# A change to a kernel

A Trainium2 kernel in Tile. Each change is traced through the code before it is run; then its result is given, and at the end why.

## The inputs

From the reference program:

~~~python
D_MODEL = 1024
BATCH = 1
SEQ = 1024
DEPTH = 2
CHUNK = 64
D_MIX = D_MODEL
EPS = 1e-6
LRU_WIDTH = 3 * D_MIX // 8
LRU_HEAD_DIM = 64
LRU_HEADS = LRU_WIDTH // LRU_HEAD_DIM
CONV_WIDTH = 4
LRU_C = 8.0
MLA_HEADS = 6
MLA_NOPE = 64
MLA_ROPE = 32
MLA_V = 64
MLA_WIDTH = MLA_HEADS * MLA_V
Q_RANK = 192
KV_RANK = 128
ROPE_THETA = 10000.0
Q_BLOCK = 128
SGU_WIDTH = D_MIX - LRU_WIDTH - MLA_WIDTH
SGU_GROUPS = 4
SGU_GROUP_DIM = SGU_WIDTH // SGU_GROUPS
SGU_BLOCK = 128
IN_SPLITS = (LRU_WIDTH, LRU_WIDTH,
             Q_RANK, KV_RANK, MLA_ROPE, MLA_WIDTH,
             SGU_WIDTH, SGU_WIDTH, SGU_WIDTH)
D_IN = sum(IN_SPLITS)
kernel_name = "hybrid_rglru_mla_sgu_sandwich"
_drawn_inputs = setup_inputs
def setup_inputs(seed: int = 0) -> dict:
    key = jax.random.key(seed)
    ks = jax.random.split(key, 24)
    f32 = jnp.float32
    def nrm(k, shape, scale):
        return jax.random.normal(k, shape, f32) * scale
    def gain(k, shape):
        return 1.0 + 0.05 * jax.random.normal(k, shape, f32)
    x = jax.random.normal(ks[0], (BATCH, SEQ, D_MODEL), f32)
    offset = jax.random.randint(ks[1], (BATCH, 1), 0, 4096, dtype=jnp.int32)
    positions = (offset + jnp.arange(SEQ, dtype=jnp.int32)[None, :]).astype(jnp.int32)
    a0 = jax.random.uniform(ks[2], (DEPTH, LRU_WIDTH), f32, minval=0.9, maxval=0.999)
    s0 = a0 ** (1.0 / LRU_C)
    lru_lambda = jnp.log(s0) - jnp.log1p(-s0)
    return {
        "x": x,
        "positions": positions,
        "pre_norm_g": gain(ks[3], (DEPTH, D_MODEL)),
        "w_in": nrm(ks[4], (DEPTH, D_MODEL, D_IN), D_MODEL ** -0.5),
        "conv_w": nrm(ks[5], (DEPTH, CONV_WIDTH, LRU_WIDTH), CONV_WIDTH ** -0.5),
        "conv_b": nrm(ks[6], (DEPTH, LRU_WIDTH), 0.02),
        "lru_wa": nrm(ks[7], (DEPTH, LRU_HEADS, LRU_HEAD_DIM, LRU_HEAD_DIM), LRU_HEAD_DIM ** -0.5),
        "lru_ba": nrm(ks[8], (DEPTH, LRU_WIDTH), 0.1),
        "lru_wx": nrm(ks[9], (DEPTH, LRU_HEADS, LRU_HEAD_DIM, LRU_HEAD_DIM), LRU_HEAD_DIM ** -0.5),
        "lru_bx": nrm(ks[10], (DEPTH, LRU_WIDTH), 0.1),
        "lru_lambda": lru_lambda,
        "q_norm_g": gain(ks[11], (DEPTH, Q_RANK)),
        "w_uq": nrm(ks[12], (DEPTH, Q_RANK, MLA_HEADS * (MLA_NOPE + MLA_ROPE)), Q_RANK ** -0.5),
        "kv_norm_g": gain(ks[13], (DEPTH, KV_RANK)),
        "w_ukv": nrm(ks[14], (DEPTH, KV_RANK, MLA_HEADS * (MLA_NOPE + MLA_V)), KV_RANK ** -0.5),
        "sgu_norm_g": gain(ks[15], (DEPTH, SGU_WIDTH)),
        "sgu_norm_b": nrm(ks[16], (DEPTH, SGU_WIDTH), 0.02),
        "sgu_w": nrm(ks[17], (DEPTH, SGU_GROUPS, SGU_BLOCK, SGU_BLOCK), SGU_BLOCK ** -0.5),
        "sgu_b": gain(ks[18], (DEPTH, SGU_GROUPS, SGU_BLOCK)),
        "branch_norm_g": gain(ks[19], (DEPTH, D_MIX)),
        "w_out": nrm(ks[20], (DEPTH, D_MIX, D_MODEL), D_MIX ** -0.5),
        "post_norm_g": gain(ks[21], (DEPTH, D_MODEL)),
    }
def setup_inputs(seed=0):
    import zlib
    import numpy as np
    out = dict(_drawn_inputs(seed))
    spreads = {}
    factors = {'lru_ba': 3.51, 'sgu_norm_g': 3.577, 'sgu_norm_b': 8.0, 'sgu_b': 3.199}
    for name, (base, spread) in spreads.items():
        noise = np.random.default_rng([zlib.crc32(name.encode()), seed]).standard_normal(out[name].shape)
        drawn = base * np.exp(spread * noise) if base else spread * noise
        out[name] = __import__('jax').numpy.asarray(drawn.astype(out[name].dtype))
    for name, factor in factors.items():
        out[name] = (out[name] * factor).astype(out[name].dtype)
    return out
~~~

## The kernel

This version passes the check below. Parts that the changes do not touch are left out, as marked.

~~~python
import numpy as np
import concourse.bass as bass
import concourse.tile as tile
from concourse import mybir
from concourse.masks import make_identity
F32 = mybir.dt.float32
F32R = mybir.dt.float32r
BF16 = mybir.dt.bfloat16
I32 = mybir.dt.int32
AF = mybir.ActivationFunctionType
ALU = mybir.AluOpType
AX = mybir.AxisListType
T = 1024
D = 1024
NT = T // 128
DEPTH = 2
EPS = 1e-6
HEADS = 6
SCALE = float(np.float32(96.0) ** np.float32(-0.5))
C_XA, C_GA, C_LAT, C_GB, C_U, C_V, C_GC = 0, 384, 768, 1120, 1504, 1760, 2016
W_ROWS = (0, 128, 256, 768, 896, 384, 512, 640)
YA, YC, YB = 0, 3, 5
RSQ = -1.0 / 8192
TWO_PI = 2.0 * np.pi
EXP_C = (1.0, 0.5, 1.0 / 6, 1.0 / 24, 1.0 / 120, 1.0 / 720, 1.0 / 5040)
def _cut(value, lowest_bit):
    q = 2.0 ** lowest_bit
    return float(np.floor(value / q) * q)
NR, NF, NH = 33, 7, 3
W_ON_V = (C_U, C_GC)
Q_ON_V = ((0, 0), (0, 1), (1, 1), (4, 0))
Y_ON_V = (2, 4, 5, 6, 8, 9, 13, 14, 16, 19, 20, 21, 23)
WO_ON_V = (1, 4, 5)
EARLY = (20, 22)
class Slots:
    def __init__(self, pool, count, width, dt, name):
        self.free_list = [pool.tile([128, width], dt, name=f"{name}{i}") for i in range(count)]
        self.owner, self.retired = {}, []
    def take(self, shape):
        t = self.free_list.pop(0)
        if len(t.shape) == len(shape) == 3:
            self.owner[id(t)] = (t, t)
            return t
        n = 1
        for d in shape[1:]:
            n *= d
        v = t[:, 0:n]
        if len(shape) == 3:
            v = v.rearrange("p (a b) -> p a b", b=shape[2])
        elif len(shape) == 4:
            v = v.rearrange("p (a b c) -> p a b c", b=shape[2], c=shape[3])
        self.owner[id(v)] = (v, t)
        return v
    def give(self, v):
        t = self.owner.pop(id(v))[1]
        if not any(t is r for r in self.retired):
            self.free_list.append(t)
    def lend(self, t):
        self.retired = [r for r in self.retired if r is not t]
        self.free_list.append(t)
    def retire(self, t):
        self.retired.append(t)
        self.free_list = [r for r in self.free_list if r is not t]
    def idle(self, t):
        return not any(t is o for _, o in self.owner.values())
def trunk_kernel(tc, A, out):
    nc = tc.nc
    keep = tc.keep_in_program_order
    V, S_, G, PE = nc.vector, nc.scalar, nc.gpsimd, nc.tensor
    cst = tc.alloc_tile_pool(name="cst", bufs=1)
    dram = tc.alloc_tile_pool(name="dram", bufs=1, space=bass.MemoryType.DRAM)
    pps = tc.alloc_tile_pool(name="pps", bufs=1, space=bass.MemoryType.PSUM)
    banks = {"P2": [pps.tile([128, 1024], F32, name=f"pw{i}") for i in range(2)],
             "P1": [pps.tile([128, 512], F32, name=f"pa{i}") for i in range(4)]}
    banks["PF"] = [p[:, c:c + 512] for c in (0, 512) for p in banks["P2"]] + banks["P1"][2:]
    banks["PG"] = banks["P1"][0:2]
    banks["PT"] = banks["P1"][0:3]
    banks["PO"] = [banks["P1"][3][:, 0:256], banks["P1"][3][:, 256:512]]
    banks["PL"] = [banks["P2"][0][:, c:c + 512] for c in (0, 512)]
    banks["PM"] = [banks["P2"][1][:, c:c + 512] for c in (0, 512)]
    banks["PH"] = [p[:, c:c + 512] for c in (0, 512) for p in banks["P2"]]
    banks["PU"] = banks["P1"][2:]
    banks["P8"] = banks["PH"] + banks["P1"]
    banks["P0"] = banks["P1"] + banks["PH"]
    banks["PK"] = banks["PG"] + banks["PM"]
    turn = dict.fromkeys(banks, -1)
    def bank(kind):
        turn[kind] = (turn[kind] + 1) % len(banks[kind])
        return banks[kind][turn[kind]]
    ring = cst.tile([128, 48, 8], F32, name="ring")
    ring_at = [0]
    def SM(n):
        ring_at[0] = (ring_at[0] + 1) % 48
        return ring[:, ring_at[0], 0:n]
    def mm3(ps, sh, sl, mh, ml, start, stop):
        PE.matmul(ps, lhsT=sh, rhs=mh, start=start, stop=False)
        PE.matmul(ps, lhsT=sh, rhs=ml, start=False, stop=False)
        PE.matmul(ps, lhsT=sl, rhs=mh, start=False, stop=stop)
    def rsqrt(ms, n, out=None):
        x, y, u = SM(n), SM(n), SM(n)
        V.tensor_scalar(out=x, in0=ms, scalar1=EPS, scalar2=None, op0=ALU.add)
        V.tensor_scalar(out=y.bitcast(I32), in0=x.bitcast(I32), scalar1=-0.5,
                        scalar2=float(0x5F3759DF), op0=ALU.mult, op1=ALU.add)
        for c in (3.0, 12.0, 768.0):
            if n == 1:
                V.scalar_tensor_tensor(out=u, in0=y, scalar=x, in1=y, op0=ALU.mult, op1=ALU.mult)
            else:
                V.tensor_tensor(out=u, in0=y, in1=y, op=ALU.mult)
                V.tensor_tensor(out=u, in0=u, in1=x, op=ALU.mult)
            V.scalar_tensor_tensor(out=y, in0=u, scalar=c, in1=y, op0=ALU.subtract, op1=ALU.mult)
        if out is not None:
            V.tensor_scalar(out=out, in0=y, scalar1=RSQ, scalar2=None, op0=ALU.mult)
        return y
    ident = cst.tile([128, 128], F32, name="ident")
    make_identity(nc, ident)
    ones = cst.tile([128, 1], F32, name="ones")
    V.memset(ones, 1.0)
    Y = cst.tile([128, 8, T], F32, name="Y")
    MQ = cst.tile([128, T], F32, name="MQ")
    par = cst.tile([128, 80], F32, name="par")
    hb = cst.tile([128, 12], F32, name="hb")
    k2 = cst.tile([128, 6], F32, name="k2")
    m2k2 = cst.tile([128, 6], F32, name="m2k2")
    CK = cst.tile([128, NT, 16], F32, name="CK")
    SK = cst.tile([128, NT, 16], F32, name="SK")
    pg = cst.tile([128, DEPTH * 8], F32, name="pg")
    bst = cst.tile([128, NT, 6], F32, name="bst")
    mv = cst.tile([128, NT, 2], F32, name="mv")
    msa, msb, msc, ra, rc, rb = [cst.tile([128, NT], F32, name=s) for s in ("msa", "msb", "msc", "ra", "rc", "rb")]
    tails = cst.tile([128, 3, 4], F32, name="tails")
    rt = cst.tile([128, 2, 64], F32, name="rt")
    RS = Slots(cst, NR, 1024, F32R, "R")
    FS = Slots(cst, NF, 1024, F32, "F")
    HS = Slots(cst, NH, 512, F32, "H")
    YS = Slots(cst, 0, 1024, F32, "Y")
    yrow = [Y[:, r] for r in range(8)]
    yhalf = [Y[:, 2 * i:2 * i + 2, 0:512] for i in range(4)]
    x1_dram = dram.tile([T, D], F32, name="x1")
    def load_x(src, t):
        x = FS.take((128, 2, 512))
        nc.sync.dma_start(out=x, in_=src[t * 128:(t + 1) * 128, :].rearrange("p (a b) -> p a b", b=512))
        return x
    def load_bcast(src):
        g = FS.take((128, 2, 512))
        nc.sync.dma_start(out=g.rearrange("p a b -> p (a b)"), in_=src.partition_broadcast(128))
        V.tensor_scalar(out=g, in0=g, scalar1=RSQ, scalar2=None, op0=ALU.mult)
        return g
    def load_pre_gain():
        st = HS.take((128, 128))
        V.memset(st, 0.0)
        nc.sync.dma_start(out=st[0:DEPTH * 8, :], in_=A["pre_norm_g"].rearrange("l (k p) -> (l k) p", p=128))
        pp = bank("P1")
        PE.transpose(pp[:, 0:128], st, ident)
        V.tensor_copy(pg, pp[:, 0:DEPTH * 8])
        HS.give(st)
    def load_params():
        prow = HS.take((128, 128))
        V.memset(prow, 0.0)
        for r, n, src in (
            (0, 24, A["conv_w"].rearrange("l t (f p) -> (l t f) p", p=128)),
            (24, 6, A["conv_b"].rearrange("l (f p) -> (l f) p", p=128)),
            (30, 6, A["lru_ba"].rearrange("l (f p) -> (l f) p", p=128)),
            (36, 6, A["lru_bx"].rearrange("l (f p) -> (l f) p", p=128)),
            (42, 6, A["lru_lambda"].rearrange("l (f p) -> (l f) p", p=128)),
            (48, 16, A["branch_norm_g"].rearrange("l (f p) -> (l f) p", p=128)),
            (64, 8, A["sgu_b"].rearrange("l g p -> (l g) p")),
            (72, 2, A["q_norm_g"][:, 0:128]),
            (74, 2, A["kv_norm_g"]),
        ):
            nc.sync.dma_start(out=prow[r:r + n, :], in_=src)
        for d in (0, 64):
            nc.sync.dma_start(out=prow[76:78, d:d + 64], in_=A["q_norm_g"][:, 128:192])
        return prow
    def turn_params(prow):
        pp = bank("P1")
        keep(PE.transpose(pp[:, 0:128], prow, ident))
        keep(V.tensor_copy(par, pp[:, 0:80]))
        HS.give(prow)
    def softplus_consts():
        V.tensor_scalar(out=hb, in0=par[:, 30:42], scalar1=0.5, scalar2=None, op0=ALU.mult)
        lam = par[:, 42:48]
        n = 6
        ab, kf, r, p, e, z, w = [SM(n) for _ in range(7)]
        V.tensor_scalar(out=ab, in0=lam, scalar1=-1.0, scalar2=None, op0=ALU.mult)
        V.tensor_tensor(out=ab, in0=ab, in1=lam, op=ALU.min)
        V.tensor_scalar(out=ab, in0=ab, scalar1=-80.0, scalar2=None, op0=ALU.max)
        V.tensor_scalar(out=kf, in0=ab, scalar1=float(1 / np.log(2)), scalar2=None, op0=ALU.mult)
        V.tensor_scalar(out=kf, in0=kf, scalar1=12582912.0, scalar2=None, op0=ALU.add)
        V.tensor_scalar(out=kf, in0=kf, scalar1=-12582912.0, scalar2=None, op0=ALU.add)
        ln2h = _cut(np.log(2), -14)
        V.scalar_tensor_tensor(out=r, in0=kf, scalar=-ln2h, in1=ab, op0=ALU.mult, op1=ALU.add)
        V.scalar_tensor_tensor(out=r, in0=kf, scalar=-float(np.log(2) - ln2h), in1=r, op0=ALU.mult, op1=ALU.add)
        V.tensor_scalar(out=p, in0=r, scalar1=EXP_C[-1], scalar2=None, op0=ALU.mult)
        for c in EXP_C[-2::-1]:
            V.scalar_tensor_tensor(out=p, in0=p, scalar=c, in1=r, op0=ALU.add, op1=ALU.mult)
        V.tensor_scalar(out=p, in0=p, scalar1=1.0, scalar2=None, op0=ALU.add)
        V.tensor_scalar(out=kf, in0=kf, scalar1=127.0, scalar2=None, op0=ALU.add)
        V.tensor_scalar(out=e.bitcast(I32), in0=kf, scalar1=8388608.0, scalar2=None, op0=ALU.mult)
        V.tensor_tensor(out=e, in0=e, in1=p, op=ALU.mult)
        V.tensor_scalar(out=z, in0=e, scalar1=2.0, scalar2=None, op0=ALU.add)
        V.reciprocal(out=z, in_=z)
        V.tensor_tensor(out=z, in0=z, in1=e, op=ALU.mult)
        V.tensor_tensor(out=w, in0=z, in1=z, op=ALU.mult)
        V.tensor_scalar(out=p, in0=w, scalar1=1.0 / 17, scalar2=None, op0=ALU.mult)
        for c in (15, 13, 11, 9, 7, 5, 3):
            V.scalar_tensor_tensor(out=p, in0=p, scalar=1.0 / c, in1=w, op0=ALU.add, op1=ALU.mult)
        V.scalar_tensor_tensor(out=p, in0=p, scalar=1.0, in1=z, op0=ALU.add, op1=ALU.mult)
        V.tensor_scalar(out=k2, in0=lam, scalar1=-1.0, scalar2=0.0, op0=ALU.mult, op1=ALU.max)
        V.scalar_tensor_tensor(out=k2, in0=p, scalar=2.0, in1=k2, op0=ALU.mult, op1=ALU.add)
        V.tensor_scalar(out=k2, in0=k2, scalar1=2.0, scalar2=None, op0=ALU.mult)
        V.tensor_scalar(out=m2k2, in0=k2, scalar1=-2.0, scalar2=None, op0=ALU.mult)
    def rope_tables():
        pos_i = cst.tile([128, NT], I32, name="pos_i")
        nc.sync.dma_start(out=pos_i, in_=A["positions"].rearrange("b (t p) -> p (b t)", p=128),
                          allow_slow_non_contiguous=True)
        frow = cst.tile([128, 16], F32, name="frow")
        nc.sync.dma_start(out=frow, in_=A["inv_freq"].partition_broadcast(128))
        pos = SM(NT)
        keep(V.tensor_copy(pos, pos_i))
        W = FS.take((128, 8, NT * 16))
        ang, q1, q2, t2, r, s2 = [W[:, i].rearrange("p (t f) -> p t f", f=16) for i in range(6)]
        V.tensor_tensor(out=ang, in0=pos.unsqueeze(2).to_broadcast([128, NT, 16]),
                        in1=frow.unsqueeze(1).to_broadcast([128, NT, 16]), op=ALU.mult)
        big, one = TWO_PI * 512, TWO_PI
        c1 = _cut(big, -1)
        c2 = _cut(big - c1, -14)
        c3 = float(big - c1 - c2)
        d1 = _cut(one, -10)
        d2 = _cut(one - d1, -23)
        d3 = float(one - d1 - d2)
        def nearest(dst, src, k):
            V.tensor_scalar(out=dst, in0=src, scalar1=float(k), scalar2=None, op0=ALU.mult)
            V.tensor_scalar(out=dst, in0=dst, scalar1=12582912.0, scalar2=None, op0=ALU.add)
            V.tensor_scalar(out=dst, in0=dst, scalar1=-12582912.0, scalar2=None, op0=ALU.add)
        def axpy(dst, q, c, src):
            V.scalar_tensor_tensor(out=dst, in0=q, scalar=-c, in1=src, op0=ALU.mult, op1=ALU.add)
        nearest(q1, ang, 1 / big)
        axpy(ang, q1, c1, ang)
        V.tensor_scalar(out=t2, in0=q1, scalar1=-c2, scalar2=None, op0=ALU.mult)
        V.tensor_tensor(out=r, in0=ang, in1=t2, op=ALU.add)
        nearest(q2, r, 1 / one)
        axpy(r, q2, d1, ang)
        V.tensor_tensor(out=r, in0=r, in1=t2, op=ALU.add)
        axpy(r, q2, d2, r)
        axpy(r, q1, c3, r)
        axpy(r, q2, d3, r)
        V.tensor_scalar(out=r, in0=r, scalar1=3.1415925, scalar2=-3.1415925, op0=ALU.min, op1=ALU.max)
        S_.activation(SK, r, AF.Sin)
        S_.activation(s2, r, AF.Sin, scale=0.5)
        V.tensor_tensor(out=s2, in0=s2, in1=s2, op=ALU.mult)
        V.tensor_scalar(out=CK, in0=s2, scalar1=-2.0, scalar2=1.0, op0=ALU.mult, op1=ALU.add)
        FS.give(W)
        TQ = FS.take((128, NT, 128))
        V.memset(TQ[:, :, 0:64], SCALE)
        for o, tab, c in ((64, CK, SCALE), (80, CK, SCALE), (96, SK, -SCALE), (112, SK, SCALE)):
            V.tensor_scalar(out=TQ[:, :, o:o + 16], in0=tab, scalar1=c, scalar2=None, op0=ALU.mult)
        for h in range(2):
            ps = bank("PL")
            for t in range(4):
                PE.transpose(ps[:, t * 128:(t + 1) * 128], TQ[:, h * 4 + t, :], ident)
            V.tensor_copy(MQ[:, h * 512:(h + 1) * 512], ps)
        FS.give(TQ)
# ... lines 263 to 275 left out
    def prenorm(xs, ns, order=lambda i: i, eng=None):
        r = row_rsqrt(xs, order=order)
        for i, (x, n) in enumerate(zip(xs, ns)):
            (eng or V).tensor_scalar(out=n, in0=x, scalar1=r[:, i:i + 1], scalar2=RSQ, op0=ALU.mult, op1=ALU.mult)
        return ns
    def turn_pair(l, xn, hT, pair, slots):
        half, o = pair // 2, (pair % 2) * 256
        for kk in range(4):
            ps = bank("P1")
            pv = ps.rearrange("p (k t) -> p k t", k=2)
            for j in range(2):
                for i in range(2):
                    PE.transpose(pv[:, j, i * 128:(i + 1) * 128],
                                 xn[i][:, kk // 2, (2 * (kk % 2) + j) * 128:(2 * (kk % 2) + j + 1) * 128], ident)
            h, lo = hT[half][kk]
# ... lines 291 to 298 left out
    def new_hT():
        return [(RS.take((128, 2, 512)), RS.take((128, 2, 512))) for _ in range(4)]
    def split(src, h, lo, eng=None):
        S_.activation(h, src, AF.Copy)
        (eng or G).tensor_tensor(out=lo, in0=src, in1=h.bitcast(F32), op=ALU.subtract)
    class W:
        def __init__(self, l, c0, n, per, now=True):
            self.n, self.per, self.parts, self.staged, self.eng = n, per, [], [], V if c0 in W_ON_V else G
            for q in range(8 // per):
                st = FS.take((128, per, n))
                nc.sync.dma_start(out=st, in_=A["w_in"][l, q * per * 128:(q + 1) * per * 128, c0:c0 + n]
                                  .rearrange("(k p) c -> p k c", p=128))
                self.staged.append(st)
                if now:
                    self.split()
        def split(self, order=lambda i: i):
            for st in self.staged:
                h, lo = RS.take((128, self.per, self.n)), RS.take((128, self.per, self.n))
                order(S_.activation(h, st, AF.Copy))
                self.eng.tensor_tensor(out=lo, in0=st, in1=h.bitcast(F32), op=ALU.subtract)
                FS.give(st)
                self.parts.append((h, lo))
            self.staged = []
        def __call__(self, k):
            h, lo = self.parts[k // self.per]
            return h[:, k % self.per], lo[:, k % self.per]
        def give(self):
            for p in self.parts:
                for t in p:
                    RS.give(t)
    def feat(ps, hT, w, m, half, ts=slice(0, 512)):
        for k in range(8):
            wh, wl = w(k)
            hh, hl = hT[half][k // 2]
            mm3(ps[:, ts], wh[:, m * 128:(m + 1) * 128], wl[:, m * 128:(m + 1) * 128], hh[:, k % 2, ts],
                hl[:, k % 2, ts], k == 0, k == 7)
    def toks(hT, w, t, n, kind="P1"):
        ps = bank(kind)
        for k in range(8):
            wh, wl = w(k)
            hh, hl = hT[t // 4][k // 2]
            o = (t % 4) * 128
            mm3(ps[:, 0:n], hh[:, k % 2, o:o + 128], hl[:, k % 2, o:o + 128], wh, wl, k == 0, k == 7)
        return ps
    def gate_in(ps, yf, half):
        th = HS.take((128, 512))
        S_.activation(th, ps, AF.Tanh, scale=0.5)
        yv = Y[:, yf, half * 512:(half + 1) * 512]
        V.scalar_tensor_tensor(out=yv, in0=th, scalar=1.0, in1=ps, op0=ALU.add, op1=ALU.mult)
        HS.give(th)
    def load_gates(l):
        st = FS.take((128, 2, 3, 128))
        V.memset(st, 0.0)
        for g, name in enumerate(("lru_wa", "lru_wx")):
            for hh in range(2):
                nc.sync.dma_start(out=st[hh * 64:(hh + 1) * 64, g, :, hh * 64:(hh + 1) * 64],
                                  in_=A[name][l].rearrange("(f e) i j -> e i f j", e=2)[hh])
        h, lo = RS.take((128, 2, 3, 128)), RS.take((128, 2, 3, 128))
        keep(S_.activation(h, st, AF.Copy))
        keep(V.tensor_tensor(out=lo, in0=st, in1=h.bitcast(F32), op=ALU.subtract))
        FS.give(st)
        return h, lo
    def conv(l, f, half, ps, xc):
        c0 = half * 512
        def w(j):
            return par[:, l * 12 + j * 3 + f:l * 12 + j * 3 + f + 1]
        S_.activation(xc[:, c0:c0 + 512], ps, AF.Identity, scale=w(3), bias=par[:, 24 + l * 3 + f:25 + l * 3 + f])
        if half == 0:
            V.tensor_copy(tails[:, f, 0:3], ps[:, 509:512])
        for s in (1, 2, 3):
            o = xc[:, c0 + s:c0 + 512]
            V.scalar_tensor_tensor(out=o, in0=ps[:, 0:512 - s], scalar=w(3 - s), in1=o, op0=ALU.mult, op1=ALU.add)
            if half == 1:
# ... lines 372 to 374 left out
    def lru_steps(l, f, xc, gw):
        c = l * 3 + f
        st = {}
        def parts():
            st["h"], st["l"] = RS.take((128, 1024)), RS.take((128, 1024))
            split(xc, st["h"], st["l"], V)
        def gates(half):
            hs = slice(half * 512, (half + 1) * 512)
            for g in range(2):
                if half == 0:
                    st["t%d" % g] = FS.take((128, 1024))
                ps = bank("PG")
                mm3(ps, gw[0][:, g, f], gw[1][:, g, f], st["h"][:, hs], st["l"][:, hs], True, True)
                S_.activation(st["t%d" % g][:, hs], ps, AF.Tanh, scale=0.5, bias=hb[:, g * 6 + c:g * 6 + c + 1])
            if half == 1:
                RS.give(st["h"])
                RS.give(st["l"])
        def e1():
            st["v"], st["a"] = FS.take((128, 1024)), FS.take((128, 1024))
            S_.activation(st["v"], st["t0"], AF.Tanh, scale=k2[:, c:c + 1], bias=k2[:, c:c + 1])
            S_.activation(st["a"], st["t0"], AF.Exp, scale=m2k2[:, c:c + 1], bias=m2k2[:, c:c + 1])
        def e2():
            a, v, e = st["a"], st["v"], st["t0"]
            V.tensor_scalar(out=a, in0=a, scalar1=1.0, scalar2=None, op0=ALU.add)
            V.scalar_tensor_tensor(out=e, in0=v, scalar=1.0, in1=a, op0=ALU.add, op1=ALU.mult)
        def e3():
            a, v, e = st["a"], st["v"], st["t0"]
            V.scalar_tensor_tensor(out=e, in0=e, scalar=4.0, in1=a, op0=ALU.subtract, op1=ALU.mult)
            V.tensor_scalar(out=a, in0=e, scalar1=-0.5, scalar2=-1.0, op0=ALU.mult, op1=ALU.add)
            S_.activation(v, v, AF.Sqrt)
        def e4():
            e, v, gx = st["t0"], st["v"], st["t1"]
            V.tensor_tensor(out=e, in0=e, in1=v, op=ALU.mult)
            V.scalar_tensor_tensor(out=gx, in0=gx, scalar=1.0, in1=xc, op0=ALU.add, op1=ALU.mult)
            FS.give(v)
            FS.give(xc)
        def e5():
            e, gx = st["t0"], st["t1"]
            V.scalar_tensor_tensor(out=e, in0=e, scalar=-0.25, in1=gx, op0=ALU.mult, op1=ALU.mult)
            V.tensor_tensor_scan(out=gx, data0=st["a"], data1=e, initial=0.0, op0=ALU.mult, op1=ALU.add)
            FS.give(e)
            FS.give(st["a"])
        def e6():
            V.scalar_tensor_tensor(out=Y[:, YA + f, :], in0=st["t1"], scalar=0.5, in1=Y[:, YA + f, :],
                                   op0=ALU.mult, op1=ALU.mult)
            FS.give(st["t1"])
        return [parts, lambda: gates(0), lambda: gates(1), e1, e2, e3, e4, e5, e6]
    pend = []
    def drain(n=1):
        for _ in range(n):
            if pend:
                pend.pop(0)()
    def stats(f0, n, ms, t0, width, eng, kind):
        sq = []
        for j in range(n):
            q = HS.take((128, 512))
            S_.activation(q, Y[:, f0 + j, t0:t0 + 512], AF.Square)
            sq.append(q)
            if j:
                eng.tensor_tensor(out=sq[0], in0=sq[0], in1=q, op=ALU.add)
                HS.give(q)
        ps = bank(kind)
        for i in range(4):
            PE.matmul(ps[:, i:i + 1], lhsT=sq[0][:, i * 128:(i + 1) * 128], rhs=ones,
                      start=True, stop=True)
        HS.give(sq[0])
        V.tensor_scalar(out=ms, in0=ps[:, 0:4],
                        scalar1=1.0 / width, scalar2=None, op0=ALU.mult)
    for r in yrow:
        FS.lend(r)
    load_pre_gain()
    xn = [load_x(A["x"][0], t) for t in range(2)]
    ws = {0: W(0, 0, 256, 4)}
    xn += [load_x(A["x"][0], t) for t in range(2, 4)]
    hT = [new_hT()]
    x4 = [load_x(A["x"][0], t) for t in range(4, NT)]
    ws[1] = W(0, 256, 256, 4, now=False)
    prow = load_params()
    prenorm(xn[:2], xn[:2])
    turn_pair(0, xn[:2], hT, 0, FS)
    prenorm(xn[2:], xn[2:])
    for p in range(2):
        prenorm(x4[2 * p:2 * p + 2], x4[2 * p:2 * p + 2], keep, G)
    turn_pair(0, xn[2:], hT, 1, FS)
    ws[1].split(keep)
    turn_params(prow)
    xn, xs = x4, FS
    for l in range(DEPTH):
        xc, last, gw = {}, [], []
        def group(g, half):
            pss = [bank("PF") for m in range(2)]
            if g == 0:
                for p in range(2):
                    for m in range(2):
                        feat(pss[m], hT, ws[g], m, half, slice(p * 256, (p + 1) * 256))
            for m in range(2):
                f = 2 * g + m
                ps = pss[m]
                if g:
                    feat(ps, hT, ws[g], m, half)
                if f < 3:
                    if half == 0:
                        xc[f] = FS.take((128, 1024))
                    conv(l, f, half, ps, xc[f])
                    if half == 1:
                        steps = lru_steps(l, f, xc[f], gw)
                        pend.extend(steps[:-1])
                        last.append(steps[-1])
                else:
                    gate_in(ps, YA + f - 3, half)
                drain(3)
            if half == 1:
                ws[g].give()
        group(0, 0)
        hT.append(new_hT())
        for p in range(2):
            turn_pair(l, xn[2 * p:2 * p + 2], hT, 2 + p, xs)
        if l:
            for r in yrow[3:]:
                FS.lend(r)
        else:
            for r in yrow[:3]:
                FS.retire(r)
        if l:
            ws[1] = W(l, 256, 256, 4)
        gw.extend(load_gates(l))
        ws[2] = W(l, 512, 256, 4, now=False)
        ws[2].split(*([keep] if l == 0 else []))
        group(1, 0)
        if l == 0:
            softplus_consts()
        group(0, 1)
        group(1, 1)
        w = W(l, C_U, 512, 2)
        group(2, 0)
        group(2, 1)
        pend.extend(last)
        pend.append(lambda: [RS.give(t) for t in gw])
        for r in yrow[3:5]:
            FS.retire(r)
        vg, ug, gg = [], [], []
        def bgain(j):
            return par[:, 48 + l * 8 + j:49 + l * 8 + j]
        sg = HS.take((128, 2, 256))
        nc.sync.dma_start(out=sg[:, 0], in_=A["sgu_norm_g"][l].partition_broadcast(128))
        nc.sync.dma_start(out=sg[:, 1], in_=A["sgu_norm_b"][l].partition_broadcast(128))
        vparts = {}
        def sgu_norm(half):
            r = rsqrt(mv[:, half * 4:half * 4 + 4, 1], 4)
            for i in range(4):
                t = half * 4 + i
                V.tensor_scalar(out=vg[half][:, i], in0=vg[half][:, i], scalar1=mv[:, t, 0:1], scalar2=r[:, i:i + 1],
                                op0=ALU.subtract, op1=ALU.mult)
        def sgu_affine(half):
            V.scalar_tensor_tensor(out=vg[half], in0=vg[half], scalar=RSQ, in1=sg[:, 0:1].to_broadcast([128, 4, 256]),
                                   op0=ALU.mult, op1=ALU.mult)
            V.tensor_tensor(out=vg[half], in0=vg[half], in1=sg[:, 1:2].to_broadcast([128, 4, 256]), op=ALU.add)
            vparts[half] = RS.take((128, 4, 256)), RS.take((128, 4, 256))
            split(vg[half], *vparts[half], G)
            FS.give(vg[half])
        def sgu_mix(half):
            h, lo = vparts[half]
            for g in range(4):
                cs = slice(g * 64, (g + 1) * 64)
                ps = bank("PG")[:, 0:256]
                mm3(ps, swh[:, g * 128:(g + 1) * 128], swl[:, g * 128:(g + 1) * 128], h[:, :, cs], lo[:, :, cs],
                    True, True)
                uv = ug[half][:, :, cs]
                V.scalar_tensor_tensor(out=uv, in0=ps.rearrange("p (n c) -> p n c", c=64),
                                       scalar=par[:, 64 + l * 4 + g:65 + l * 4 + g], in1=uv,
                                       op0=ALU.add, op1=ALU.mult)
            RS.give(h)
            RS.give(lo)
        wgc = W(l, C_GC, 256, 4)
        for t in range(NT):
            if t % 4 == 0:
                vg.append(FS.take((128, 4, 256)))
                ug.append(FS.take((128, 4, 256)))
            ps = toks(hT, w, t, 512, "P8")
            v = vg[t // 4][:, t % 4]
            S_.activation(v, ps[:, 256:512], AF.Gelu_apprx_tanh)
            V.bn_stats(out=bst[:, t], in_=v)
            V.bn_aggr(out=mv[:, t], in_=bst[:, t])
            S_.activation(ug[t // 4][:, t % 4], ps[:, 0:256], AF.Gelu_apprx_tanh)
            if t == 3:
                pend.extend([lambda: sgu_norm(0), lambda: sgu_affine(0)])
            drain(2)
        w.give()
        drain(100)
        sw = HS.take((128, 4, 128))
        nc.sync.dma_start(out=sw, in_=A["sgu_w"][l].rearrange("g i j -> i g j"))
        V.memset(sw[0:64, :, 64:128], 0.0)
        swp = bank("PH")
        for g in range(4):
            PE.transpose(swp[:, g * 128:(g + 1) * 128], sw[:, g], ident)
        HS.give(sw)
        swt = RS.take((128, 2, 512))
        swh, swl = swt[:, 0], swt[:, 1]
        split(swp[:, 0:512], swh, swl, V)
        if l == 0:
            rope_tables()
        pend.extend([lambda: sgu_norm(1), lambda: sgu_affine(1), lambda: sgu_mix(0), lambda: sgu_mix(1)])
        w, wl = wgc, W(l, C_LAT, 352, 2)
        for t in range(NT):
            if t % 4 == 0:
                gg.append(FS.take((128, 4, 256)))
            ps = toks(hT, w, t, 256, "PK")
            th = HS.take((128, 256))
            S_.activation(th, ps[:, 0:256], AF.Tanh, scale=0.5)
# ... lines 584 to 591 left out
        def sgu_gate(half):
            V.scalar_tensor_tensor(out=ug[half], in0=ug[half], scalar=0.5, in1=gg[half], op0=ALU.mult, op1=ALU.mult)
            for i in range(4):
                S_.activation(gg[half][:, i], ug[half][:, i], AF.Square, scale=1.0 / 16,
                              accum_out=msc[:, half * 4 + i:half * 4 + i + 1])
            FS.give(gg[half])
        def ratios():
            rsqrt(msa, NT, ra)
            rsqrt(msc, NT, rc)
            q = SM(NT)
            V.scalar_tensor_tensor(out=q, in0=msa, scalar=EPS, in1=ra, op0=ALU.add, op1=ALU.mult)
            V.tensor_tensor(out=rc, in0=q, in1=rc, op=ALU.mult)
        def gain_a():
            for j in range(3):
                V.tensor_scalar(out=Y[:, YA + j], in0=Y[:, YA + j], scalar1=bgain(j), scalar2=None, op0=ALU.mult)
        def sgu_out(half):
            assert all(FS.idle(r) for r in yrow[3:5])
            for i in range(4):
                t = half * 4 + i
                V.tensor_scalar(out=ug[half][:, i], in0=ug[half][:, i], scalar1=rc[:, t:t + 1], scalar2=None,
                                op0=ALU.mult)
            for j in range(2):
                ps = bank("PM")[:, 0:512]
                for i in range(4):
                    PE.transpose(ps[:, i * 128:(i + 1) * 128], ug[half][:, i, j * 128:(j + 1) * 128], ident)
                S_.activation(Y[:, YC + j, half * 512:(half + 1) * 512], ps, AF.Copy, scale=bgain(6 + j))
            FS.give(ug[half])
# ... lines 619 to 630 left out
        for t in range(NT):
# ... lines 632 to 651 left out
            if t % 4 == 3:
                half = t // 4
                hs = slice(half * 512, (half + 1) * 512)
                for b in range(3):
                    tp = bank("PG")[:, 0:512]
                    for i in range(4):
                        PE.transpose(tp[:, i * 128:(i + 1) * 128],
                                     latn[2 * half + i // 2][:, i % 2, b * 128:(b + 1) * 128], ident)
                    if b == 1:
# ... lines 661 to 673 left out
        def load_uq(r0, n, gcol):
            st = FS.take((128, 6, 128))
            for d in range(0, 128, n):
                nc.sync.dma_start(out=st[d:d + n, :, 0:96],
                                  in_=A["w_uq"][l, r0:r0 + n, :].rearrange("r (h c) -> r h c", c=96))
            g = par[:, gcol:gcol + 1]
            for o, i, c in ((96, 80, 16), (112, 64, 16), (0, 0, 96)):
                V.tensor_scalar(out=st[:, :, o:o + c], in0=st[:, :, i:i + c], scalar1=g, scalar2=RSQ, op0=ALU.mult,
# ... lines 682 to 694 left out
        nc.sync.dma_start(out=st, in_=A["w_ukv"][l])
        V.tensor_scalar(out=st, in0=st, scalar1=par[:, 74 + l:75 + l], scalar2=RSQ, op0=ALU.mult, op1=ALU.mult)
        ukh, ukl = RS.take((128, 2, 6, 64)), RS.take((128, 2, 6, 64))
        sv = st.rearrange("p (h s c) -> p s h c", s=2, c=64)
        for s in range(2):
            split(sv[:, s], ukh[:, s], ukl[:, s], V)
        FS.give(st)
        vs, vt, qs, kbs = {}, [], {}, {0: kb}
        def values(t):
            ps = bank("P1")
            ts = slice(t * 128, (t + 1) * 128)
            mm3(ps[:, 0:384], kvh[:, ts], kvl[:, ts], ukh[:, 1].rearrange("p h c -> p (h c)"),
                ukl[:, 1].rearrange("p h c -> p (h c)"), True, True)
            if t % 2 == 0:
                vs["a", t // 2] = RS.take((128, 2, 4, 128))
            if t % 4 == 0:
                vs["b", t // 4] = RS.take((128, 4, 2, 128))
            va, vb = vs["a", t // 2], vs["b", t // 4]
            v = [va[:, t % 2, h] for h in range(4)] + [vb[:, t % 4, h] for h in range(2)]
            pv = ps[:, 0:384].rearrange("p (h c) -> p h c", c=64)
            for d, h0, h1 in ((va[:, t % 2], 0, 4), (vb[:, t % 4], 4, 6)):
                S_.activation(d[:, :, 0:64], pv[:, h0:h1], AF.Copy)
                V.tensor_tensor(out=d[:, :, 64:128], in0=pv[:, h0:h1], in1=d[:, :, 0:64].bitcast(F32), op=ALU.subtract)
            vt.append(v)
        def more_keys(p):
            kb = kbs.setdefault(p, [])
            while len(kb) < 2:
                kb.append((RS.take((128, 1024)), RS.take((128, 1024))))
                for i in range(2):
                    S_.activation(kb[-1][i][64:128], kb0[i][64:128].bitcast(F32), AF.Copy)
        def keys(p):
            kb = kbs[p % 2]
            for half in range(2):
                hs = slice(half * 512, (half + 1) * 512)
                ps = bank("P1" if p == 0 else "PT")
                wh = ukh[:, 0, 2 * p:2 * p + 2].rearrange("p h c -> p (h c)")
                wl = ukl[:, 0, 2 * p:2 * p + 2].rearrange("p h c -> p (h c)")
                mm3(ps, wh, wl, kvh[:, hs], kvl[:, hs], True, True)
                for e in range(2):
                    src = ps[e * 64:(e + 1) * 64]
                    kh, kl = kb[e]
                    S_.activation(kh[0:64, hs], src, AF.Copy)
                    V.tensor_tensor(out=kl[0:64, hs], in0=src, in1=kh[0:64, hs].bitcast(F32), op=ALU.subtract)
            if p == 2:
                for t in (ukh, ukl, kvh, kvl):
                    RS.give(t)
        def drop_keys(p):
            for e in kbs[p]:
                for t in e:
                    RS.give(t)
        def queries(h, half):
            hs = slice(half * 512, (half + 1) * 512)
            ps = bank("PU" if not vt else "PT")
            mm3(ps, uq[0][h], uq[1][h], qh0[:, hs], ql0[:, hs], True, False)
            PE.matmul(ps, lhsT=uq[2][h], rhs=q1[:, hs], start=False, stop=False)
            PE.matmul(ps, lhsT=uq[3][h], rhs=q1[:, hs], start=False, stop=True)
            qm = HS.take((128, 512))
            V.tensor_tensor(out=qm, in0=ps, in1=MQ[:, hs], op=ALU.mult)
            q = RS.take((128, 2, 512))
            split(qm, q[:, 0], q[:, 1], V if (h, half) in Q_ON_V else G)
            HS.give(qm)
            qs[h, half] = q
            if (h, half) == (HEADS - 1, 1):
                for t in (*uqs, qh0, ql0, q1):
                    RS.give(t)
        probs = {}
        def scores(h, j):
            kh, kl = kbs[h // 2 % 2][h % 2]
            q = qs[h, j // 2]
            if j < 2:
                pair = FS.take((128, 2, 512))
                pw = bank("P2")
            else:
                pair = None
            res = []
            for i in (2 * j, 2 * j + 1):
                n = (i + 1) * 128
                o = (i % 4) * 128
                sh, sl = q[:, 0, o:o + 128], q[:, 1, o:o + 128]
                ps = bank("P2") if j >= 2 else pw[:, (i % 2) * 512:(i % 2 + 1) * 512]
                step = n // 2 if n == 640 else 512
                for c0 in range(0, n, step):
                    w = max(256, min(step, n - c0))
                    o0 = c0 // step * 512
                    mm3(ps[:, o0:o0 + w], sh, sl, kh[:, c0:c0 + w], kl[:, c0:c0 + w], True, True)
                    if c0 <= i * 128 < c0 + step:
                        d0 = o0 + i * 128 - c0 + 64
                        V.memset(ps[0:64, d0:d0 + 64], -1e30)
                if step < 512:
                    sv = ps.rearrange("p (a b) -> p a b", b=512)[:, :, 0:step]
                else:
                    sv = ps[:, 0:n].rearrange("p (a b) -> p a b", a=1)
                mx, sm, rs = SM(1), SM(1), SM(1)
                V.tensor_reduce(out=mx, in_=sv, axis=AX.XY, op=ALU.max, negate=True)
                p = FS.take((128, 1024)) if j >= 2 else pair[:, i % 2]
                S_.activation(p[:, 0:n].rearrange("p (a b) -> p a b", a=sv.shape[1]), sv, AF.Exp, bias=mx, accum_out=sm)
                V.reciprocal(out=rs, in_=sm)
                G.tensor_scalar(out=p[:, 0:n], in0=p[:, 0:n], scalar1=rs, scalar2=1.0, op0=ALU.mult, op1=ALU.mult)
                res.append(p)
            probs[h, j] = res, [pair] if j < 2 else res
            if j % 2 == 1:
                RS.give(q)
            if j == 3 and h in (3, 5):
                drop_keys(h // 2 % 2)
        def mixv(h, j):
            p, held = probs.pop((h, j))
            nb = 2 * j + 2
            o = bank("PO")
            for b0 in range(0, nb, 2):
                ps = bank("PT")
                pv = ps.rearrange("p (b q) -> p b q", b=2)
                end = b0 == nb - 2
                for c, b in ((0, b0 + 1), (1, b0)):
                    for i in range(2):
                        if not (end and c == 0 and i == 0):
                            PE.transpose(pv[:, c, i * 128:(i + 1) * 128], p[i][:, b * 128:(b + 1) * 128], ident)
                pt = RS.take((128, 2, 512))
                c0 = 128 if end else 0
                if end:
                    G.memset(pt[:, :, 0:128].bitcast(F32), 0.0)
                split(ps[:, c0:512], pt[:, 0, c0:512], pt[:, 1, c0:512], V)
                for c, b in ((1, b0), (0, b0 + 1)):
                    sv = vt[b][h]
                    for part in range(2):
                        PE.matmul(o, lhsT=sv, rhs=pt[:, part, c * 256:(c + 1) * 256],
                                  start=(b == 0 and part == 0), stop=(b == nb - 1 and part == 1))
                RS.give(pt)
            for t in held:
                FS.give(t)
            r0 = (h % 2) * 64
            mine, other = slice(r0, r0 + 64), slice(64 - r0, 128 - r0)
            tmp = HS.take((128, 256))
            S_.activation(tmp[mine], o[other], AF.Copy, scale=0.5)
            V.scalar_tensor_tensor(out=tmp[mine], in0=o[mine], scalar=0.5, in1=tmp[mine],
                                   op0=ALU.mult, op1=ALU.add)
            yv = Y[mine, YB + h // 2, j * 256:(j + 1) * 256]
            (V if units.index((h, j)) in Y_ON_V else G).tensor_tensor(out=yv, in0=yv, in1=tmp[mine], op=ALU.mult)
            HS.give(tmp)
        wo = []
        def tile_cols(t):
            return ((0, 512), (512, 768), (768, 1024)) if t == NT - 1 else ((0, 1024),)
        def project(t, a, b, bufs=None):
            ts = slice(t * 128, (t + 1) * 128)
            yh, yl, z = bufs or (RS.take((128, 8, 128)), RS.take((128, 8, 128)), FS.take((128, 2, 512)))
            split(Y[:, a:b, ts], yh[:, a:b], yl[:, a:b], G)
            ps = bank("P2")
            zf = z.rearrange("p a b -> p (a b)")
            for c0, c1 in tile_cols(t):
                c = slice(c0, c1)
                for k in range(a, b):
                    for d in range(c0, c1, 512):
                        cs = slice(d, min(d + 512, c1))
                        mm3(ps[:, cs], yh[:, k], yl[:, k], wo[k][0][:, cs], wo[k][1][:, cs], k == a, k == b - 1)
                if a == 0:
                    S_.activation(zf[:, c], ps[:, c], AF.Copy, scale=ra[:, t:t + 1])
                else:
                    V.scalar_tensor_tensor(out=zf[:, c], in0=ps[:, c], scalar=rb[:, t:t + 1], in1=zf[:, c],
                                           op0=ALU.mult, op1=ALU.add)
            return yh, yl, z
        def load_wo():
            k = len(wo)
            r = W_ROWS[k]
            st = FS.take((128, 1024))
            nc.sync.dma_start(out=st, in_=A["w_out"][l, r:r + 128, :])
            h, lo = RS.take((128, 1024)), RS.take((128, 1024))
# ... lines 860 to 872 left out
        def prepare(n):
            if n < len(units):
                h, j = units[n]
                if j == 0 and h % 2 == 0:
                    keys(h // 2)
                if j % 2 == 0:
                    queries(h, j // 2)
# ... lines 880 to 912 left out
        for n in range(len(units)):
# ... lines 914 to 916 left out
            mixv(*units[n])
            if n >= len(units) - 4 and n % 2:
                half = units[n][1] // 2
                hv = slice(half * 4, half * 4 + 4)
                stats(YB, 3, msb[:, hv], half * 512, 384, V, "P0")
                rsqrt(msb[:, hv], 4, rb[:, hv])
            while len(wo) < 8 and n >= 8 and len(RS.free_list) >= 7 and len(FS.free_list) >= 3:
                load_wo()
            if n in EARLY and len(wo) >= 5:
                started[EARLY.index(n)] = project(EARLY.index(n), 0, 5)
        for v in vs.values():
# ... lines 928 to 975 left out
        FS.give(gpost)
    for p in (pps, dram, cst):
        p.release()
def kernel(x, positions, pre_norm_g, w_in, conv_w, conv_b, lru_wa, lru_ba, lru_wx, lru_bx, lru_lambda, q_norm_g, w_uq,
# ... lines 980 to 982 left out
    arrays = dict(locals())
    arrays = {k: np.ascontiguousarray(v) for k, v in arrays.items() if not k.startswith("_")}
    arrays["inv_freq"] = (10000.0 ** (-np.arange(16) / 16.0)).astype(np.float32)
    nc = _bacc.Bacc("TRN2", target_bir_lowering=False, num_devices=1)
    A = {k: nc.dram_tensor(f"in_{k}", v.shape, mybir.dt.from_np(v.dtype), kind="ExternalInput").ap()
         for k, v in arrays.items()}
    out = nc.dram_tensor("out_y", arrays["x"].shape, F32, kind="ExternalOutput").ap()
    with tile.TileContext(nc, schedule_with_timeline_sim=True) as tc:
        trunk_kernel(tc, A, out)
    res = _run(nc, [{f"in_{k}": v for k, v in arrays.items()}], core_ids=[0])
    return res.results[0]["out_y"]
~~~

## The check

Each version is built for the chip and then run in the instruction-level simulator with its race detector on. The run must end, and the outputs must be finite and agree with the reference within bounds. A version can fail by a data race, a semaphore race, a deadlock, NaN or inf, wrong values, a read of memory that it has not written, or a refusal by the build. The simulator fills memory that was never written with NaN and refuses most reads of bytes that still belong to an earlier tile. Tile gives a tile its slot at its first write; tiles of one tag take their slots in the order in which the code first writes them, while other ready work may be reordered; a deadlock over slots is found when the kernel is built. The race detector takes semaphore waits and drains, with what follows from them, as order. Queue order serves between TensorE's matmuls and transposes, except in the row-tile case below; on another engine it does not order a compute instruction's write after an earlier compute instruction's read, whatever the distance. It also counts as data races, when nothing orders them, two engines on one PSUM bank and 32-partition quadrant, reads included; two matmuls from different row tiles of one tiling mode into one bank and quadrant; and two Pool instructions in which different Q7 cores both read or both write the same 16 partitions, the cores being counted from each operand's start partition. A wait on an engine's compute instruction covers its earlier compute instructions. Most reads of SBUF or PSUM bytes last written under another tensor's name are refused, padding included.

## Change 1, to the kernel above

~~~diff
--- before.py
+++ after.py
@@ -115,6 +115,11 @@
     make_identity(nc, ident)
     ones = cst.tile([128, 1], F32, name="ones")
     V.memset(ones, 1.0)
+    mask_a = cst.tile([1, 128], BF16, name="mask_a")
+    mask_b = cst.tile([1, 64], BF16, name="mask_b")
+    V.memset(mask_a, 0.0)
+    V.memset(mask_a[:, 0:64], 1.0)
+    V.memset(mask_b, -1e30)
     Y = cst.tile([128, 8, T], F32, name="Y")
     MQ = cst.tile([128, T], F32, name="MQ")
     par = cst.tile([128, 80], F32, name="par")
@@ -177,11 +182,10 @@
         keep(V.tensor_copy(par, pp[:, 0:80]))
         HS.give(prow)
     def softplus_consts():
-        V.tensor_scalar(out=hb, in0=par[:, 30:42], scalar1=0.5, scalar2=None, op0=ALU.mult)
         lam = par[:, 42:48]
         n = 6
         ab, kf, r, p, e, z, w = [SM(n) for _ in range(7)]
-        V.tensor_scalar(out=ab, in0=lam, scalar1=-1.0, scalar2=None, op0=ALU.mult)
+        keep(V.tensor_scalar(out=ab, in0=lam, scalar1=-1.0, scalar2=None, op0=ALU.mult))
         V.tensor_tensor(out=ab, in0=ab, in1=lam, op=ALU.min)
         V.tensor_scalar(out=ab, in0=ab, scalar1=-80.0, scalar2=None, op0=ALU.max)
         V.tensor_scalar(out=kf, in0=ab, scalar1=float(1 / np.log(2)), scalar2=None, op0=ALU.mult)
@@ -483,6 +487,8 @@
                 else:
                     gate_in(ps, YA + f - 3, half)
                 drain(3)
+                if l == 0 and (g, half, m) == (0, 1, 0):
+                    softplus_consts()
             if half == 1:
                 ws[g].give()
         group(0, 0)
@@ -502,7 +508,7 @@
         ws[2].split(*([keep] if l == 0 else []))
         group(1, 0)
         if l == 0:
-            softplus_consts()
+            V.tensor_scalar(out=hb, in0=par[:, 30:42], scalar1=0.5, scalar2=None, op0=ALU.mult)
         group(0, 1)
         group(1, 1)
         w = W(l, C_U, 512, 2)
@@ -775,11 +781,12 @@
                 step = n // 2 if n == 640 else 512
                 for c0 in range(0, n, step):
                     w = max(256, min(step, n - c0))
+                    diag = c0 <= i * 128 < c0 + step
                     o0 = c0 // step * 512
-                    mm3(ps[:, o0:o0 + w], sh, sl, kh[:, c0:c0 + w], kl[:, c0:c0 + w], True, True)
-                    if c0 <= i * 128 < c0 + step:
+                    mm3(ps[:, o0:o0 + w], sh, sl, kh[:, c0:c0 + w], kl[:, c0:c0 + w], True, not diag)
+                    if diag:
                         d0 = o0 + i * 128 - c0 + 64
-                        V.memset(ps[0:64, d0:d0 + 64], -1e30)
+                        PE.matmul(ps[:, d0:d0 + 64], lhsT=mask_a, rhs=mask_b, start=False, stop=True)
                 if step < 512:
                     sv = ps.rearrange("p (a b) -> p a b", b=512)[:, :, 0:step]
                 else:
~~~

### Trace

1. The hunks in order.
- Constants: `mask_a` [1,128] and `mask_b` [1,64], BF16, in pool `cst`, with three VectorE memsets.
- `softplus_consts`: loses the `hb` write and puts `keep` on the first `ab` write.
- `group`: calls `softplus_consts()` at l=0, (g, half, m) = (0,1,0), after `drain(3)`.
- After `group(1, 0)`: only the `hb` write remains.
- `scores`: the last `mm3` matmul of the diagonal chunk gets stop=False, and a K=1 matmul into `ps[:, d0:d0+64]` replaces the VectorE memset of `ps[0:64, d0:d0+64]`. This touches the `P2` banks.

2. Space per partition, with small tiles rounded up to 32 B. R is 33·4096 = 135168, F is 28672, H is 6144, `Y` is 32768 and `MQ` is 4096, which gives 206848. `ident` 512, `ones` 32, `par` 320, `hb` 64, `k2` and `m2k2` 64, `CK` and `SK` 1024, `pg` 64, `bst` 192, `mv` 64, six row tiles 192, `tails` 64, `rt` 512, `ring` 1536, `pos_i` and `frow` 96 add 4736, which gives 211584. The masks add 256 + 128, so 211968. The Trainium skill's SBUF page gives about 208 KiB usable, which leaves about 900 B. Some lines are left out, and any allocation in them cannot be counted. The printed total fits.

3. Who writes the masks before the first read? `V.memset(mask_a, 0.0)` covers all 128 columns of partition 0, `V.memset(mask_a[:, 0:64], 1.0)` overwrites the first 64, and `V.memset(mask_b, -1e30)` covers all 64. Tile tracks the overlap of the two writes and the TensorE read under the same names. Nothing rewrites these tiles, so no slot turns over. BF16 has the exponent range of fp32, so -1e30 stays finite. The writes go to SBUF, so the 4-byte PSUM rule does not touch them.

4. Is `hb` ready for its first reader? `gates` reads `hb[:, g * 6 + c...]`. Inside `group`, steps are put on `pend` only when half == 1. In layer 0 the first such call is `group(0, 1)`. The `hb` write stands after `group(1, 0)` and before `group(0, 1)`. The drains in `group(0, 0)` and `group(1, 0)` find `pend` empty. `par` was written by `turn_params` before the loop. This closes.

5. Are `k2` and `m2k2` written before `e1`? In `group(0, 1)` with m=0, f=0, the list gains parts, gates(0), gates(1), e1 to e5. `drain(3)` runs exactly parts, gates(0) and gates(1), and none of them names `k2`. Then `softplus_consts()` runs. At m=1 the next `drain(3)` runs e1, e2, e3, and e1 reads `k2[:, c:c + 1]`, which is now traced after its write. With one more drained step the read would have preceded the write, so the margin is exact, but it holds. Layer 1 reads columns 3 to 5 of the same persistent tile, filled by the six-column pass in layer 0.

6. Can the moved block disturb the ring or form a cycle? `SM` hands out 7 of 48 rows, used only inside the function; older rows are revisited under Tile's tracking of `ring`. The function takes no Slots buffer and no bank. The new `keep` comes after the kept `ws[2].split` and `load_gates` instructions and before the kept `pos` copy in `rope_tables`. Each kept instruction depends only on work written earlier, such as `par`, so an edge along program order adds no backward edge. No cycle follows.

7. Are the new matmul's operands legal? `lhsT=mask_a` has K=1, M=128; `rhs=mask_b` has K=1, N=64; the output is [128,64] fp32 in PSUM. Both operands are BF16 at partition 0, contracting over one partition. The result is mask_a[m]·mask_b[n]: -1e30 for partitions 0 to 63 and -0.0 for 64 to 127. Adding this leaves the lower half unchanged and drives the upper half to about -1e30, the memset's region.

8. Do the columns fall inside the chunk just written, in the same bank?
- i=0: n=128, w=256, d0=64, columns 64 to 127, inside 0 to 255.
- i=3: w=512, d0=448, ending at 512; `ps` is a 512-column half of `pw`, one bank.
- i=4: n=640, step=320. At c0=0, 512 is not below 320, so diag is false and stop is True. At c0=320, o0=512, d0=512+512-320+64=768, inside 512 to 831.
- i=5: c0=512, w=256, d0=704, ending at 768, inside 512 to 767.
- i=7: c0=512, w=512, d0=960, ending at 1024.
Every target lies in the bank that the chunk's first matmul opened.

9. Does start=False add there rather than overwrite? By the Trainium skill's PSUM page, the first `mm3` matmul with start=True clears the bank's bits and sets those of its columns over the written quadrants. All 128 partitions are written, so every bit under columns d0 to d0+63 is set and the mask adds. No other start=True enters this bank between the `mm3` and the mask.

10. Does stop=True on 64 columns leave the others in an open group? The same page says `last_mm` behaves as 0x0 and has no observable effect on hardware. The values of the other columns are final after the third `mm3` matmul. A stricter group check in the builder is unknown, so it is not a ground for failure.

11. Is the mask ordered against the `mm3` writes? K=1 starts at partition 0, a smaller row extent than the K=128 matmuls. The PSUM collision rule concerns different row tiles of one tiling mode; here the K=1 matmul is on the first row group and the others use the full array, so they are not two distinct row tiles of one mode. The page also says that matmuls complete in program order. This stays the riskiest place.

12. Readers of `ps`: with the memset gone, `V.tensor_reduce(... in_=sv ...)` takes its dependency from the mask matmul, and Tile adds that wait, which also covers the earlier matmuls of the queue. The ScalarE Exp depends on `mx`, so the two readers stay apart. Masked entries give exp(-1e30 + mx), which is 0; each row still has unmasked keys, so `sm` is positive and the reciprocal is finite.

13. No fault was found in the printed lines. The riskiest new access is the K=1 accumulating matmul on the open bank, closed by `start=False` after the `mm3` start on the same columns and by TensorE program order. The next is the `k2` read in e1, closed by the call after `drain(3)` at m=0. The forecast is a pass, with residual doubt over mixed row extents and the narrow stop.

Verdict before the run: it passes the check (chance of passing: 84 in 100).

### Result

The version passed the check. It also gave the right result on a Trainium2 chip.

## Why change 1 passed

A near version read memory that it had not written, or went out of bounds:

~~~text
RuntimeError: Attempt to read data for sbuf tensor hb_85 (id: 14) accessed memory that's uninitialized
~~~

From that version to this one:

~~~diff
--- before.py
+++ after.py
@@ -183,9 +183,8 @@
         HS.give(prow)
     def softplus_consts():
-        V.tensor_scalar(out=hb, in0=par[:, 30:42], scalar1=0.5, scalar2=None, op0=ALU.mult)
         lam = par[:, 42:48]
         n = 6
         ab, kf, r, p, e, z, w = [SM(n) for _ in range(7)]
-        V.tensor_scalar(out=ab, in0=lam, scalar1=-1.0, scalar2=None, op0=ALU.mult)
+        keep(V.tensor_scalar(out=ab, in0=lam, scalar1=-1.0, scalar2=None, op0=ALU.mult))
         V.tensor_tensor(out=ab, in0=ab, in1=lam, op=ALU.min)
         V.tensor_scalar(out=ab, in0=ab, scalar1=-80.0, scalar2=None, op0=ALU.max)
@@ -489,4 +488,6 @@
                     gate_in(ps, YA + f - 3, half)
                 drain(3)
+                if l == 0 and (g, half, m) == (0, 1, 0):
+                    softplus_consts()
             if half == 1:
                 ws[g].give()
@@ -507,7 +508,7 @@
         ws[2].split(*([keep] if l == 0 else []))
         group(1, 0)
+        if l == 0:
+            V.tensor_scalar(out=hb, in0=par[:, 30:42], scalar1=0.5, scalar2=None, op0=ALU.mult)
         group(0, 1)
-        if l == 0:
-            softplus_consts()
         group(1, 1)
         w = W(l, C_U, 512, 2)
~~~

The easiest break was in `group(0, 1)` of layer 0. At m=0 it queues eight steps, and `drain(3)` at once runs `parts`, `gates(0)` and `gates(1)`. The gates read `hb[:, g * 6 + c:g * 6 + c + 1]` as the Tanh bias. At m=1 the next `drain(3)` starts with `e1`, which reads `k2` and `m2k2`.

In the near version the `hb` write stood inside `softplus_consts()`, which was called only after `group(0, 1)` had returned. The drained gates therefore read `hb` before any instruction wrote it. The message names that tensor: `hb_85`, "uninitialized". The reader is likely the first gate activation. `e1` would have read `k2` too early by the same order; that was not run to a message.

In this version `V.tensor_scalar(out=hb, ...)` stands before `group(0, 1)`, and `softplus_consts()` runs after the m=0 `drain(3)`, before the m=1 drain.

The deciding rule comes from the check's terms and the message: an activation's read of a never-written bias is refused. A read placed ahead of its only write in code order has no earlier write to depend on.

The trace in hindsight. Steps 4 and 5 decided the case: `pend` is empty until `group(0, 1)`, the `hb` write precedes that call, and the first three drained steps do not touch `k2`. Recounted, `steps[:-1]` holds eight steps, so `e1` is the fourth.

Step 2 (211968 bytes, about 900 left) could not count allocations in left-out lines; the build fitted. Step 10 left the builder's handling of a narrow `stop=True` open. Step 11 read the row-tile rule for a K=1 matmul beside K=128 ones without a skill page that states that case. The pass settles these for build and simulator, and the right chip result covers the values there. Step 13 ranked the mask matmul first and the `k2` read second and did not name the `hb` order, though the near version failed on `hb`.

To carry over. When a setup block is moved past calls that drain a queue of deferred steps, count the steps each drain runs and check that every constant they read is written earlier in code order.
